# A change to a kernel

A Trainium2 kernel in raw Bass. Each change is traced through the code before it is run; then its result is given, and at the end why.

## The inputs

From the reference program:

~~~python
D_MODEL = 1024
BATCH = 1
SEQ = 512
DEPTH = 2
N_MIXERS = 2
N_CONV = (DEPTH + 1) // 2
N_ATTN = DEPTH // 2
CONV_WIDTH = 31
N_HEADS = 8
HEAD_DIM = D_MODEL // (2 * N_HEADS)
V_DIM = 2 * HEAD_DIM
Q_BLOCK = 128
NUM_BUCKETS = 32
MAX_EXACT = NUM_BUCKETS // 2
MAX_DISTANCE = 128
D_FF = int(math.ceil(8 * D_MODEL / 3 / 256) * 256)
PLE_DIM = 256
EPS = 1e-6
CHUNK = 64
A_HEADS = 8
A_HEAD_DIM = 64
A_WIDTH = A_HEADS * A_HEAD_DIM
IDX_HEADS = 8
IDX_DIM = 64
TOPK_MAX = 256
B_WIDTH = 512
B_GROUPS = 8
SHORT_CONV = 3
C_WIDTH = 512
POOL_WINDOWS = (2, 4, 8, 16)
C_GROUPS = len(POOL_WINDOWS)
C_GROUP_DIM = C_WIDTH // C_GROUPS
D_HEADS = 8
D_NOPE = 64
D_ROPE = 32
D_V = 64
Q_LORA = 384
KV_LORA = 256
ROPE_BASE = 10000.0
D_FF_2 = 2816
FFN_CONV = 3
LN_EPS = 1e-5
RMS_EPS = 1e-6
DN_ALPHA = (2 * DEPTH) ** 0.25
DN_BETA = (8 * DEPTH) ** -0.25
NEG = -1e30
EVEN_IN = sum(EVEN_SIZES)
EVEN_OUT = A_WIDTH + B_WIDTH
ODD_SIZES = (C_WIDTH, Q_LORA, KV_LORA, D_ROPE)
N_ODD = DEPTH // 2
def setup_inputs(seed=0):
    out = dict(first_inputs(seed))
    for name, value in second_inputs(seed + 1).items():
        if name != "x":
            out[name + "_2"] = value
    return out
def setup_inputs(seed=0):
    import zlib
    import numpy as np
    out = dict(_drawn_inputs(seed))
    spreads = {}
    factors = {'attn_lambda_k2': 2.992,
     'ple_norm_g': 3.713,
     'ada_b_2': 3.18,
     'ln_mix_g_2': 3.728,
     'ln_mix_b_2': 3.979,
     'ln_ffn_g_2': 3.982,
     'ln_ffn_b_2': 4.013,
     'q_norm_g_2': 8.0,
     'w_uq_2': 4.317,
     'kv_norm_g_2': 8.0}
    for name, (base, spread) in spreads.items():
        noise = np.random.default_rng([zlib.crc32(name.encode()), seed]).standard_normal(out[name].shape)
        drawn = base * np.exp(spread * noise) if base else spread * noise
        out[name] = __import__('jax').numpy.asarray(drawn.astype(out[name].dtype))
    for name, factor in factors.items():
        out[name] = (out[name] * factor).astype(out[name].dtype)
    return out
~~~

## The kernel

This version passes the check below. Parts that the changes do not touch are left out, as marked.

~~~python
import math
from contextlib import ExitStack
import concourse.bass as bass
import numpy as np
from concourse import mybir
F32 = mybir.dt.float32
F32R = mybir.dt.float32r
ALU = mybir.AluOpType
ACT = mybir.ActivationFunctionType
AX = mybir.AxisListType
P = 128
S = 512
D = 1024
DC = D // P
NB = S // P
FF = 2816
FC = FF // P
HC = FC // 2
CONV = 31
SHIFTS = 4
# ... lines 21 to 27 stand in the diff
BUCKETS = 32
DN_ALPHA = 4 ** 0.25
EPS_RMS, EPS_LN = 1e-6, 1e-5
NEG = -1e30
TAKEN = -3e38
TOPK = 128
QL, KVL, ROPE, NOPE = 384, 256, 32, 64
QK_DIM = NOPE + ROPE
WINDOWS = (2, 4, 8, 16)
RING = 4
# ... lines 38 to 41 left out
QUARTER = P // SHIFTS
SLOT = 2048
HALVES = (slice(0, S // 2), slice(S // 2, S))
# ... lines 45 to 47 left out
PARAM_WIDTHS = [
    ("conv_norm_g", 8), ("conv_b_pw1", 16), ("lambda", 4), ("q_norm_g", 1), ("conv_dw_w", 8 * (CONV - OWN_FROM)), ("conv_tap_rows", SHIFTS * sum(TAP_GROUPS)), ("conv_dw_b", 8),
# ... lines 50 to 61 left out
CONST_WIDTHS = [("ones", P), ("eps", 2), ("zero", 1), ("spread", QUARTER), ("ident", P), ("flip", P), ("ones64", P), ("key_fold", P), ("chunkmask", P),
# ... lines 63 to 78 left out
def plan_slots():
    stages, loads, tiles_after, split_no, width = {}, [], [], [], []
    tiles = splits = 0
    def stage(name, slots, tiles_of_slot, transfers=1):
        nonlocal tiles, splits
        stages[name] = (len(loads), slots, tiles)
        for j in range(slots):
# ... lines 86 to 91 left out
            width.append(HC * P if down else WIDTHS.get(name, SLOT))
# ... lines 93 to 96 left out
    stage("pw1", DC, 2, 2)
# ... lines 98 to 125 left out
    so_far, landed_due = [0] * RING, []
    for k, n in enumerate(loads):
        so_far[k % RING] += 16 * n
        landed_due.append(so_far[k % RING])
    return stages, landed_due, tiles_after, split_no, width, hi_free
class Step:
    def __init__(self, first, counter=None, unroll=0):
        self.first, self.counter, self.unroll = first, counter, unroll
# ... lines 134 to 152 left out
    def next(self, sem, n=1):
# ... lines 154 to 159 left out
        self.engine, self.sem = engine, sem
# ... lines 161 to 177 left out
def build(nc, a, out):
    stages, landed_due, tiles_after, split_no, slot_width, hi_free = plan_slots()
    n_slots = len(slot_width)
    with ExitStack() as ctx:
        place = [-(-nc.sbuf_base // 32) * 32]
        def region(floats, *tensors):
            made = [nc.alloc_sbuf_tensor_at(name, [P, n_], dt, offset=place[0] + 4 * at) for name, at, n_, dt in tensors]
            place[0] += -(-4 * floats // 32) * 32
            return made if len(made) > 1 else made[0]
        def sb(name, width, dt=F32):
            return region(width, (name, 0, width, dt))
        def sem(name):
            return ctx.enter_context(nc.semaphore(name))
        pairs = [region(SLOT, (f"weight_raw{s}", 0, SLOT, F32), (f"weight_lo{s}", 0, SLOT, F32R)) for s in range(RING)]
        raw, w_lo = [r for r, _ in pairs], [l for _, l in pairs]
        hi_ring = [sb(f"weight_hi{s}", SLOT, F32R) for s in range(HI_RING)]
        h = sb("h", DC * S)
        u_hi, u_lo = sb("u_hi", DC * S, F32R), sb("u_lo", DC * S, F32R)
        act, act_hi, act_lo, ahead, hidden = region(FC * S, ("act", 0, FC * S, F32), ("act_hi", 0, HC * S, F32R),
                                            ("act_lo", HC * S, HC * S, F32R), ("ahead", 21 * S + P, P, F32R), ("hidden", 21 * S + 2 * P, P, F32R))
        arena, slopes, *behind_hi = region(8192, ("arena", 0, 8192, F32), ("slopes", 4096, HEADS * P, F32R),
                                           ("behind_hi0", 4096, SLOT, F32R), ("behind_hi1", 4096 + SLOT, SLOT, F32R))
# ... lines 200 to 202 left out
        p_sb, p_lo, p_hi, last_hi = region(4 * S, ("p_sb", 0, 4 * S, F32), ("p_lo", 0, 2 * S, F32R), ("p_hi", 2 * S, 2 * S, F32R),
                                           ("last_hi", 0, SLOT, F32R))
        mod = sb("mod", 96)
        small = sb("small", 64)
        ada_rows = sb("ada_rows", 6 * D // TURN)
        norm_gain, norm_shift = sb("norm_gain", 3 * DC), sb("norm_shift", 3 * DC)
        ps = ctx.enter_context(nc.psum_tensor("ps", [P, 8, S], F32))
        bias_rows = nc.dram_tensor("bias_rows", [HEADS, 640], F32).ap()
        def chunk(t, c, n=1):
            return t[:, c * S:(c + n) * S]
# ... lines 213 to 215 left out
        def w_hi(k):
# ... lines 217 to 220 left out
            return act_hi[:, 0:SLOT] if k == third_wo else hi_ring[k % HI_RING]
# ... lines 222 to 224 left out
        def pcol_at(name, st, f):
            if st.counter is None:
                return pcol(name, f(st.first))
            return par[:, bass.ds(st.at(lambda j: PARAM_AT[name] + f(j)), 1)]
        def chunk_at(t, st, f):
            if st.counter is None:
                return chunk(t, f(st.first))
            return t[:, bass.ds(st.at(lambda j: f(j) * S), S)]
        def const(name, width=None):
            at = CONST_AT[name]
            return con[:, at:at + (width or dict(CONST_WIDTHS)[name])]
# ... lines 236 to 244 left out
        ada_turned = arena[:, D:2 * D]
        ada_slot = [arena[:, (6 + s) * D:(7 + s) * D] for s in range(2)]
        conv_out = arena[:, 0:DC * S]
# ... lines 248 to 274 left out
        PADW = CONV - 1 + S
        SHIFTED = S + SHIFTS * (max(TAP_GROUPS) - 1)
        conv_in = [act[:, i * PADW:(i + 1) * PADW] for i in range(3)]
        side_at = 3 * PADW
        side_acc = [act[:, side_at + i * S:side_at + (i + 1) * S] for i in range(2)]
# ... lines 280 to 282 left out
        shifted = [act[:, shifted_at + i * SHIFTS * SHIFTED:shifted_at + (i + 1) * SHIFTS * SHIFTED] for i in range(2)]
        group_base = [sum(TAP_GROUPS[:c]) for c in range(DC + 1)]
        diagonals = arena[:, DC * S:DC * S + group_base[DC] * P]
        early = arena[:, (DC - 2) * S:(DC - 2) * S + 648]
        side_base = [sum(SIDE_TAPS[:c]) for c in range(DC)]
        side_adds = [sum(SIDE_TAPS[:c]) - c for c in range(DC + 1)]
        side_turns = [(c, t, 1 if t == 0 else t + 2) for c in range(DC) for t in range(SIDE_TAPS[c] - 2)]
        def quarter(j):
            return slice(j * QUARTER, (j + 1) * QUARTER)
        def conv_tile(t):
            return ps[:, t % CONV_BANKS]
        def tap_bank(c):
            return ps[:, 0] if c == DC - 1 else ps[:, 5 - c % 2]
        def tap_weights(c, g, j):
            at = (group_base[c] + g) * P + j * QUARTER
            return diagonals[:, at:at + QUARTER]
        def shifted_part(c, j, at, width):
            return shifted[c % 2][:, j * SHIFTED + at:j * SHIFTED + at + width]
# ... lines 301 to 306 left out
        def distance_rows(g):
            return slice(0, 64) if g % 2 else slice(64, P)
# ... lines 309 to 320 left out
        cond = small[:, 0:8]
        qkv_root, value_root = sum2, small[:, 8:12]
        landed = [sem(f"weights_landed{s}") for s in range(RING)]
        ada_landed = [sem(f"ada_landed{s}") for s in range(2)]
        inputs_landed = sem("inputs_landed")
        x_landed = [sem(f"x_landed{c}") for c in range(DC)]
        par_landed, con_landed = sem("par_landed"), sem("con_landed")
# ... lines 328 to 333 stand in the diff
        bias_stored = sem("bias_stored")
        out_stored = sem("out_stored")
        tile_done = sem("tile_done")
        tile_used = sem("tile_used")
        h_ready = sem("h_ready")
        squared = sem("squared")
        summed = sem("summed")
# ... lines 341 to 376 left out
        side_added = sem("side_added")
        side_used = sem("side_used")
        diagonals_built = sem("diagonals_built")
        shifts_landed = [sem(f"shifts_landed{s}") for s in range(2)]
        pe_taps_done = sem("pe_taps_done")
        pe_taps_used = sem("pe_taps_used")
# ... lines 383 to 426 left out
        def head_rows(h_, width):
            return slice(64 * (h_ % 2), 64 * (h_ % 2) + 64)
        def tok(b):
            return slice(b * P, (b + 1) * P)
        full_half = ps[:, 7, 0:S // 2]
        block = ctx.enter_context(nc.Block())
        @block.sync
        def _(sp):
            n = Tally()
# ... lines 436 to 444 stand in the diff
                    transfer.then_inc(half_landed[j], 16)
            sp.dma_start(con[:, 0:CONSTS_FIRST], a["consts"][:, 0:CONSTS_FIRST]).then_inc(ones_landed, 16)
            sp.dma_start(par[:, 0:PARAMS_FIRST], a["params"][:, 0:PARAMS_FIRST]).then_inc(par_first_landed, 16)
            input_chunk(0)
            half_slot(0, 0)
            input_chunk(1)
# ... lines 451 to 456 left out
            sp.dma_start(par[:, PARAMS_FIRST:], a["params"][:, PARAMS_FIRST:]).then_inc(par_landed, 16)
            def load(name, sources, unroll=4, only=None):
                k0, slots, _ = stages[name]
                def body(st):
                    s = (k0 + st.first) % RING
                    if k0 + st.first >= RING:
                        sp.wait_ge(tile_done, st.at(lambda j: tiles_after[k0 + j - RING]))
                    for dst, src in sources(st, raw[s]):
                        sp.dma_start(dst, src).then_inc(landed[s], 16)
                if only is not None:
                    body(Step(only))
                    return
                run_steps(sp, slots, body, unroll, peel=4)
            def columns(w, st, f, width=256):
                w = w.rearrange("(c p) n -> p c n", p=P)
                if st.counter is None:
                    return w[:, :, f(st.first):f(st.first) + width]
                return w[:, :, bass.ds(st.at(f), width)]
            def k_by(slot, kc, width):
# ... lines 476 to 481 stand in the diff
                        (k_by(slot[:, 0:DC * P], DC, P), columns(wa, st, lambda j: at_a + j * P, P)),
                        (k_by(slot[:, DC * P:], kb, P), columns(wb, st, lambda j: at_b + j * P, P)),
                    ]
                return f
            def ffn(i, gate, up, dn, at_b=0):
                for z, part in enumerate("ab"):
# ... lines 488 to 514 stand in the diff
            ffn(0, a["ffn_w_gate"][0], a["ffn_w_up"][0], a["ffn_w_down"][0])
            load("ple0", pair(a["ple_w_gate"][0], a["ple_w_proj"][0], kb=2))
            w = a["attn_w_qkv"]
            def load_unit(u):
                name = QKV_UNITS[u]
                j = int(name[-1])
                load(name, pair(w, w, j * P, D + j * P) if name.startswith("qk") else plain(w, 2 * D + j * 256))
            def load_bias(hd):
                if hd >= 2:
                    sp.wait_ge(max_done, 2 * NB * (hd - 1))
                sp.dma_start(bias_tab[hd % 2], bass.AP(bias_rows.tensor, hd * 640, [[1, P], [1, S]])).then_inc(bias_landed[hd % 2], 16)
            for u in range(4):
                load_unit(u)
            sp.wait_ge(bias_stored, 16)
            sp.wait_ge(mod_ready, n.next(mod_ready))
# ... lines 530 to 535 left out
            load("wo", plain(a["attn_w_o"]), only=0)
            load("wo", plain(a["attn_w_o"]), only=1)
            load_bias(7)
            load("wo", plain(a["attn_w_o"]), only=2)
            load("wo", plain(a["attn_w_o"]), only=3)
            sp.wait_ge(tile_done, stages["wo"][2] + 1)
            sp.dma_start(p_sb[:, 0:2 * S].rearrange("p (c n) -> p c n", c=2), a["p_t"][1].rearrange("(c p) n -> p c n", p=P)).then_inc(p_landed, 16)
            ffn(1, a["ffn_w_gate"][1], a["ffn_w_up"][1], a["ffn_w_down"][1])
            load("ple1", pair(a["ple_w_gate"][1], a["ple_w_proj"][1], kb=2))
            def load_rows(heads):
                for g in heads:
                    r = distance_rows(g)
                    sp.dma_start(even_q(g)[r], a["position"][r, 0:S]).then_inc(rows_landed, 16)
                    sp.dma_start(even_k(g)[r], a["position"][r, (1 + g) * S:(2 + g) * S]).then_inc(rows_landed, 16)
            load_rows(range(0, HEADS, 2))
            w = a["ev_w_in"]
            load("e_index", plain(w, 1536))
            def key_and_w(st, slot):
                to = slot[:, 0:DC * P].rearrange("p (c n) -> p c n", c=DC)
                wr = w.rearrange("(c p) n -> p c n", p=P)
                return [(to[:, :, 0:72], wr[:, :, 2048:2120]), (to[:, :, 72:P], wr[:, :, 2048:2048 + P - 72])]
            load("e_keyw", key_and_w)
            sp.wait_ge(mod_ready, n.next(mod_ready))
            sp.dma_start(slopes_raw, a["late"][:, 0:HEADS * P]).then_inc(tables_landed, 16)
            load("e_qk", plain(w, 0))
            sp.wait_ge(scores_ready, 8 * HEADS + 3 * HEADS)
            load_rows(range(1, HEADS, 2))
            load("e_v", plain(w, 1024))
            load("e_conv", pair(w, w, 2632, 3144))
            load("e_gate", plain(w, 2120))
            load("e_out", plain(a["ev_w_out"]))
            sp.wait_ge(tile_done, stages["e_out"][2] + 1)
            sp.dma_start(rope_tab, a["late"][:, HEADS * P:]).then_inc(tables_landed, 16)
            ffn(2, a["ffn_w_up2"][0], a["ffn_w_up2"][0], a["ffn_w_down2"][0], at_b=FF)
            load("o_in", plain(a["od_w_in"]))
            load("o_uq", plain(a["w_uq"], 0, 3))
            load("o_ukv", lambda st, slot: [(k_by(slot, 2, D), a["w_ukv"].rearrange("(c p) n -> p c n", p=P))])
            load("o_pool", lambda st, slot: [(k_by(slot, 4, P), a["pool_w"].rearrange("g c d -> c g d"))])
            load("o_out", plain(a["od_w_out"]))
            ffn(3, a["ffn_w_up2"][1], a["ffn_w_up2"][1], a["ffn_w_down2"][1], at_b=FF)
            for z, cols in enumerate(HALVES):
                for c in (range(DC), (0, 1, 2, 3, 4, 6, 7, 5))[z]:
                    if c < ACT_OUT[z]:
                        sp.wait_ge(h_out, ACT_OUT[0] * z + c + 1)
                    else:
                        sp.wait_ge(h_out_dve, (DC - ACT_OUT[0]) * z + c - ACT_OUT[z] + 1)
                    sp.dma_start(out[c * P:(c + 1) * P, cols], chunk(h, c)[:, cols]).then_inc(out_stored, 16)
            sp.wait_ge(out_stored, 2 * 16 * DC)
        @block.tensor
        def _(pe):
# ... lines 586 to 588 left out
            def slot_of(name, st):
# ... lines 590 to 592 left out
                return w_hi(k), w_lo[k % RING]
            def raw_slot(name, j=0):
                k = stages[name][0] + j
                pe.wait_ge(landed[k % RING], landed_due[k])
                return raw[k % RING]
# ... lines 598 to 614 left out
            def stage_gemm(name, x=(xu, xu), kc=(DC, DC), wait=True, behind=None, order=range(DC), stat=None, drain=False, fill=0, begun=None, free=None):
                t0 = stages[name][2]
                cols = plain_cols if name in PLAIN else pair_cols
                last = stages[name][1] - 1
                def drained():
                    w = slot_of(name, Step(last))
                    banks = [open_tile(t0, Step(last), 2, i) for i in range(2)]
# ... lines 622 to 681 left out
                rest(name, body, (last if drain or seam is not None else last + 1) - first, first)
                if drain:
                    drained()
                if seam is not None:
                    w = slot_of(name, Step(last))
# ... lines 687 to 747 left out
            def chunk_sums(c0, c1):
                for c in range(c0, c1):
                    pe.wait_ge(h_ready, c + 1)
                    pe.matmul(ps[:, 4], ones, chunk(conv_out, c), start=c == 0, stop=False)
# ... lines 752 to 762 left out
            def mean_stat(s, z):
                cols = HALVES[z]
# ... lines 765 to 776 left out
            def variance_stat(s, z):
                cols = HALVES[z]
# ... lines 779 to 786 left out
            def token_halves(s, w_of, x, kc):
# ... lines 788 to 790 left out
                def part(j, z, bank):
                    cols = HALVES[z]
# ... lines 793 to 805 left out
            def behind_seam(name, behind=None):
# ... lines 807 to 811 left out
                for z, cols in enumerate(HALVES):
                    for at, (j, k) in enumerate(first_ahead if z else in_turn):
# ... lines 814 to 860 left out
            def attention(kind, behind_first=None):
# ... lines 862 to 869 left out
                def out_ahead(first, last):
# ... lines 871 to 877 left out
                    for q in range(first, last):
# ... lines 879 to 954 left out
            def qkv_attention():
# ... lines 956 to 991 left out
                def score_pairs(g, blocks):
# ... lines 993 to 997 left out
                    for b in blocks:
# ... lines 999 to 1005 left out
                        for comp in range(2):
                            r = slice(64 * comp, 64 * comp + 64)
# ... lines 1008 to 1023 left out
                def weigh(g):
# ... lines 1025 to 1029 left out
                    for kc in range(NB):
                        mm = pe.matmul(ps[:, 7, kc * P:S], v_sb[:, kc * D + g * P:kc * D + (g + 1) * P], probs_t("diff", g, kc),
                                       start=kc == 0, stop=kc == NB - 1)
                    mm.then_inc(o_done, 1)
                def head_sums(g):
# ... lines 1035 to 1039 left out
                    lower, upper = slice(0, 64), slice(64, P)
                    for t, bank, rows_of in ((0, 6, (lower, upper)), (1, 3, (upper, lower))):
                        for r in (lower, upper):
                            to = rows_of[0] if r is lower else rows_of[1]
                            mm = pe.matmul(ps[to, bank], ones[r, 0:64], sq[t][r], start=True, stop=True)
# ... lines 1045 to 1115 left out
            def keep_at_work(count, bank):
                for _ in range(count):
                    pe.matmul(bank, ones, con[:, 0:S], start=True, stop=True)
# ... lines 1119 to 1130 left out
            def pe_taps(c):
                pe.wait_ge(shifts_landed[c % 2], 16 * SHIFTS * (c // 2 + 1))
                pe.wait_ge(diagonals_built, c + 1)
                if 2 <= c < DC - 1:
                    pe.wait_ge(pe_taps_used, c - 1)
                for g in range(TAP_GROUPS[c]):
                    for j in range(SHIFTS):
# ... lines 1138 to 1143 stand in the diff
                        pe.wait_ge(tile_used, BANKS + t - CONV_BANKS + 1)
                    return conv_tile(t)
                k0 = stages["pw1"][0]
                def high_passes(j, i, k):
                    w = pair_cols((w_hi(k0 + j), w_lo[j]), i, k)
                    hi, lo = xu(k)
                    pe.matmul(conv_tile(2 * j + i), w[0], hi, start=k == 0, stop=False)
# ... lines 1151 to 1182 left out
                for c in range(1, DC):
# ... lines 1184 to 1188 left out
                    w = slot_of("pw1", Step(c))
                    for i in range(2):
                        if c == 1 and i == 0:
                            continue
                        if c >= 2 and i == 1:
                            pe_taps(c - 2)
# ... lines 1195 to 1201 left out
                        mm.then_inc(tile_done, 1)
                    if c == 1:
                        bias_products()
                    if c == 2:
                        pe.wait_ge(bias_sb, 1)
                        pe.wait_ge(con_landed, 16)
# ... lines 1208 to 1214 stand in the diff
            pe.wait_ge(tile_used, BANKS + stages["pw2"][2])
            keep_at_work(6, ps[:, 2])
            stage_gemm("pw2", drain=True, fill=2)
            for i in range(2):
                for part in "ab":
                    stage_gemm(f"up{i}{part}", wait=part == "a", stat=rms_stat if part == "a" else None)
# ... lines 1221 to 1235 left out
            def qk_steps(steps):
                t0 = stages["e_qk"][2]
                for s in steps:
# ... lines 1239 to 1244 left out
                    mm = product(ps[:, (t0 + 2 * j + i) % BANKS], plain_cols((w_hi(no), w_lo[no % RING]), i, k), xu(k), k == 0, k == DC - 1)
# ... lines 1246 to 1255 left out
            for b in range(1, NB):
                for hd in range(HEADS):
                    if item >= 4:
                        pe.wait_ge(relu_used, item - 3)
                    r = slice(64 * (hd % 2), 64 * (hd % 2) + 64)
# ... lines 1261 to 1348 left out
        def _(dve):
# ... lines 1350 to 1373 left out
            def ln_apply(src):
# ... lines 1375 to 1383 left out
                link(dve.scalar_tensor_tensor(var, var, 1.0 / D, rinv[1], ALU.mult, ALU.subtract))
# ... lines 1385 to 1387 left out
                def centre(c):
                    link(dve.scalar_tensor_tensor(chunk(src, c), ps[:, 4], -1.0 / D, chunk(src, c), ALU.mult, ALU.add))
# ... lines 1390 to 1401 left out
            def seam(s, gate, first):
# ... lines 1403 to 1409 left out
                def add(c, tile, cols, done):
                    hc, bank, by = chunk(h, c)[:, cols], tile[:, cols], mod[:, gate + c:gate + c + 1]
                    if first:
                        link(dve.tensor_scalar(bank, bank, by, None, ALU.mult))
                        dve.scalar_tensor_tensor(hc, hc, DN_ALPHA, bank, ALU.mult, ALU.add).then_inc(done, 1)
                    else:
                        dve.scalar_tensor_tensor(hc, bank, by, hc, ALU.mult, ALU.add).then_inc(done, 1)
                def half_add(c, z):
                    if z == 0:
                        dve.wait_ge(half_tile, 2 * s + c - (DC - 3))
                        add(c, ps[:, (t0 + c - 2) % BANKS], HALVES[0], h_half)
                    else:
                        dve.wait_ge(tile_done, t0 + c + 1)
                        add(c, ps[:, (t0 + c) % BANKS], HALVES[1], tile_used)
                def variance(z):
                    v = var[:, HALVES[z]]
                    dve.wait_ge(mean_sq, 2 * s + z + 1)
                    dve.wait_ge(var_half, 2 * s + z + 1)
                    link(dve.scalar_tensor_tensor(v, v, 1.0 / D, rinv[1][:, HALVES[z]], ALU.mult, ALU.subtract))
                    dve.tensor_scalar(v, v, 0.0, None, ALU.max).then_inc(var_ok, 1)
                def centre(z, chunks):
                    cols = HALVES[z]
                    dve.wait_ge(mean_neg, 2 * s + z + 1)
                    for c in chunks:
                        x = chunk(h, c)[:, cols]
                        link(dve.scalar_tensor_tensor(x, ps[:, 4, cols], -1.0 / D, x, ALU.mult, ALU.add), 0 if c == chunks[-1] else 1)
                def scale(c, z):
                    x = chunk(h, c)[:, HALVES[z]]
                    if c >= DC // 2:
                        dve.wait_ge(centred_half, 8 * s + 4 * z + c - DC // 2 + 1)
                    dve.tensor_tensor(x, x, root[:, HALVES[z]], ALU.mult).then_inc(xn_half, 1)
                def low(c, z):
                    cols = HALVES[z]
                    dve.wait_ge(hi_half, 16 * s + 8 * z + c + 1)
                    dve.tensor_tensor(chunk(u_lo, c)[:, cols], full_half, chunk(u_hi, c)[:, cols].bitcast(F32), ALU.subtract).then_inc(x_half, 1)
                def operand_low(c, z):
                    if c % 2 == 0:
# ... lines 1447 to 1449 left out
                        link(dve.tensor_scalar(full_half, chunk(h, c)[:, HALVES[z]], norm_gain[:, at:at + 1], norm_shift[:, at:at + 1], ALU.mult, ALU.add))
                    low(c, z)
                def finish(c, z):
                    x = chunk(h, c)[:, HALVES[z]]
                    dve.wait_ge(xn_half, 16 * s + 8 * z + c + 1)
                    dve.tensor_scalar(x, x, pcol("ln_ffn_g", DC + c), pcol("ln_ffn_b", DC + c), ALU.mult, ALU.add).then_inc(h_out_dve, 1)
                for c in range(DC - 2):
                    dve.wait_ge(tile_done, t0 + c + 1)
                    add(c, ps[:, 4 + c if first and c < 2 else (t0 + c) % BANKS], slice(0, S), tile_used)
                    dve.wait_ge(tile_used, BANKS + t0 + c + 1)
                    for k, x in enumerate((chunk(h, c), sq[c % 2])):
                        to = (sum1, sum2)[k] if c == DC - 3 else sum_in[k]
                        if k:
                            dve.wait_ge(squared, q0 + c + 1)
                        if c == 0:
                            link(dve.tensor_copy(to, x))
                        else:
                            link(dve.tensor_tensor(to, sum_in[k], x, ALU.add))
# ... lines 1468 to 1520 left out
            def mixer_gains():
                for i, (name, at, sh) in enumerate((("ln_mix", 0, 24), ("ln_ffn", 0, 48), ("ln_mix", DC, 72))):
                    cut_ = slice(i * DC, (i + 1) * DC)
# ... lines 1524 to 1529 left out
            def residual(name, bias=None, gate=None, sums=True, scaled=False, gain=None, between=None):
# ... lines 1531 to 1536 left out
                def body(st):
# ... lines 1538 to 1540 left out
                    if ln:
                        g = mod[:, gate + st.first:gate + st.first + 1] if st.counter is None else \
                            mod[:, bass.ds(st.at(lambda j: gate + j), 1)]
# ... lines 1544 to 1582 left out
            def ada_step(layer, st, jj):
                first = jj(st.first)
                s = first % 4
                for kk in range(2):
                    dve.wait_ge(ada_landed[kk], st.at(lambda j: 16 * (layer * 24 + jj(j) + 1)))
                    by = cond[:, 2 * s + kk:2 * s + kk + 1]
                    for z, acc in enumerate(ada_acc):
# ... lines 1590 to 1595 left out
                if s == 3:
                    folded = lambda k: st.at(lambda j: layer * 12 + (jj(j) - s) // 4 * 2 + k)
                    for z, acc in enumerate(ada_acc):
# ... lines 1599 to 1607 left out
                    else:
                        rows = ada_rows[:, bass.ds(st.at(lambda j: (jj(j) - s) // 4 * TURN), TURN)]
# ... lines 1610 to 1636 left out
            def up_conv_stage(i, layer, part):
# ... lines 1638 to 1641 left out
                def body(st):
                    link.step(st)
                    par_ = st.first % 2
                    tiles = [(act_tmp[par_], z), (rinv[par_], FC + z)]
# ... lines 1646 to 1652 left out
                    dve.sem_inc(h_ready, 1)
# ... lines 1654 to 1871 left out
            for i in range(3):
                link(dve.memset(conv_in[i][:, 0:CONV - 1], 0.0))
# ... lines 1874 to 1897 left out
            t0 = stages["pw1"][2]
# ... lines 1899 to 1902 left out
            def square_sum(c):
                dve.wait_ge(squared, q0 + c + 1)
                if c == 0:
                    link(dve.tensor_copy(ps[:, 7], sq[0]))
                else:
                    link(dve.tensor_tensor(sum2 if c == DC - 2 else ps[:, 7], ps[:, 7], sq[c % 2], ALU.add))
                dve.sem_inc(summed, 1)
                if c == DC - 2:
                    dve.sem_inc(sums_ready, 1)
# ... lines 1912 to 1915 left out
            def conv_gate(c):
                bank = conv_tile(2 * c)
                dve.wait_ge(act_done, a0 + c + 1)
                if c >= 3:
                    dve.wait_ge(pe_taps_done, c - 2)
                    dve.wait_ge(side_ready, side_base[c - 2])
                link(dve.scalar_tensor_tensor(conv_in[c % 3][:, CONV - 1:], bank, pcol("conv_b_pw1", c),
                                              act_tmp[c % 2], ALU.add, ALU.mult))
                dve.sem_inc(tile_used, 2)
                dve.sem_inc(conv_in_ready, 1)
            def conv_taps(c):
                cin = conv_in[c % 3]
                taps = range(PE_TAPS[c], CONV - SIDE_TAPS[c])
                tap = lambda t: pcol("conv_dw_w", c * (CONV - OWN_FROM) + t - OWN_FROM)
                own, y = (ps[:, 6], ps[:, 3]), chunk(conv_out, c)
                for k, t in enumerate(taps):
                    x, acc = cin[:, t:t + S], own[k % 2]
                    last = t == taps[-1]
                    if k < 2:
                        link(dve.tensor_scalar(acc, x, tap(t), None, ALU.mult), 1)
                    else:
                        link(dve.scalar_tensor_tensor(y if last else acc, x, tap(t), acc, ALU.mult, ALU.add), 0 if last else 1)
                    if k == (3 if c == DC - 1 else len(taps) - 3) and c:
# ... lines 1939 to 1948 stand in the diff
                link(dve.tensor_tensor(tap_bank(c), tap_bank(c), chunk(conv_out, c), ALU.add))
                dve.wait_ge(side_added, side_adds[c + 1])
                link(dve.tensor_tensor(chunk(conv_out, c), tap_bank(c), side_acc[c % 2], ALU.add))
                dve.sem_inc(side_used, 1)
                dve.sem_inc(pe_taps_used, 1)
                dve.sem_inc(h_ready, 1)
            dve.wait_ge(rinv_done, n.next(rinv_done))
            conv_scale(0)
            conv_gate(0)
            bias_input()
            dve.wait_ge(par_landed, 16)
            for c in range(DC):
                conv_taps(c)
# ... lines 1962 to 1970 stand in the diff
            for i in range(2):
                if i == 0:
                    dve.wait_ge(bias_stored, 16)
                for part in "ab":
                    up_stage(i, part)
                    if part == "a":
# ... lines 1977 to 2161 left out
        def _(pool):
            inverses = [0]
            def low_halves(name, first, last):
                k0 = stages[name][0]
                def body(st):
                    j = first + st.first
                    at = lambda x: k0 + first + x
                    r, width = (k0 + j) % RING, slot_width[k0 + j]
                    pool.wait_ge(w_rounded, st.at(lambda x: split_no[at(x)]))
                    parts = 1 if name in ("pw1", "pw2") else 2
                    for z in range(parts):
                        cols = slice(z * width // parts, (z + 1) * width // parts)
                        low_part = pool.tensor_tensor(w_lo[r][:, cols], raw[r][:, cols], w_hi(k0 + j)[:, cols].bitcast(F32),
                                                      ALU.subtract)
                    low_part.then_inc(w_ready, 1)
                run_steps(pool, last - first, body, 4)
            def centre_conv():
                pool.wait_ge(mean_copied, 1)
                for c in range(DC // 2, DC):
                    pool.tensor_tensor(chunk(conv_out, c), chunk(conv_out, c), sum1, ALU.add).then_inc(centred, 1)
            def centre(s):
                for z, cols in enumerate(HALVES):
# ... lines 2184 to 2193 left out
            def side_sums(c):
                sums = side_acc[c % 2], side_second
                for q, (of, t, i) in enumerate(side_turns):
# ... lines 2197 to 2199 left out
                    if t >= 2:
                        pool.wait_ge(side_added, side_adds[c] + t - 1)
                    pool.tensor_tensor(sums[t % 2], sums[t % 2], side_prod[q % 3], ALU.add).then_inc(side_added, 1)
                pool.wait_ge(side_added, side_adds[c] + SIDE_TAPS[c] - 2)
                pool.tensor_tensor(sums[0], sums[0], sums[1], ALU.add).then_inc(side_added, 1)
            def build_diagonals(c):
                n_, at = TAP_GROUPS[c] * SHIFTS, PARAM_AT["conv_tap_rows"] + SHIFTS * group_base[c]
                pool.tensor_tensor(diagonals[:, group_base[c] * P:group_base[c + 1] * P].rearrange("p (t n) -> p t n", t=n_),
                                   const("spread").unsqueeze(1).to_broadcast([P, n_, QUARTER]),
                                   par[:, at:at + n_].unsqueeze(2).to_broadcast([P, n_, QUARTER]), ALU.mult).then_inc(diagonals_built, 1)
            for j in range(2):
                for z, (rounded, low_done) in enumerate(((first_rounded, first_low), (w_rounded, w_ready))):
# ... lines 2212 to 2217 left out
                    for q in range(2 * z, 2 * z + 2):
                        cols = slice(q * SLOT // 4, (q + 1) * SLOT // 4)
                        low = pool.tensor_tensor(w_lo[j][:, cols], raw[j][:, cols], w_hi(j)[:, cols].bitcast(F32), ALU.subtract)
                    low.then_inc(low_done, 1)
            for c in range(DC):
                if c < DC - 2:
                    low_halves("pw1", c + 2, c + 3)
# ... lines 2225 to 2233 left out
            for name, (_, slots, _) in stages.items():
                if name in UNSPLIT or name in ("pw1", "pw2"):
# ... lines 2236 to 2269 left out
        def _(sc):
# ... lines 2271 to 2287 left out
            def split(k):
                st, f = (Step(0), lambda _: k) if isinstance(k, int) else k
                slot = f(st.first)
                if slot >= n_slots or split_no[slot] == 0:
                    return
                if slot >= HI_RING:
                    sc.wait_ge(tile_done, st.at(lambda j: hi_free[f(j)]))
                sc.wait_ge(landed[slot % RING], st.at(lambda j: landed_due[f(j)]))
                width = slot_width[slot]
                sc.activation(w_hi(slot)[:, 0:width], raw[slot % RING][:, 0:width], ACT.Copy).then_inc(w_rounded, 1)
# ... lines 2298 to 2306 left out
            def residual(name, ln, per=2, gain=None):
# ... lines 2308 to 2341 left out
                if gain is not None:
                    link.begin(0)
                    sc.wait_ge(stat_done, n.next(stat_done))
                    inverse_root(ps[:, 4], 1.0 / D, eps_rms, rinv[0])
# ... lines 2346 to 2348 left out
            def inverse_root(src, scale, eps, to, done=rinv_done, mark=None, root=None):
                link(sc.activation(to, src, ACT.Ln, bias=eps, scale=scale))
                if mark is not None:
                    sc.sem_inc(mark, 1)
                sc.activation(to if root is None else root, to, ACT.Exp, scale=-0.5).then_inc(done, 1)
            def ln(eps, src, func, gain, shift):
                link.begin(0)
                sc.wait_ge(stat_done, n.next(stat_done))
                sc.activation(rinv[1], ps[:, 4], ACT.Square, scale=1.0 / D).then_inc(mean_done, 1)
                sc.activation(sum1, ps[:, 4], ACT.Copy, scale=-1.0 / D).then_inc(mean_copied, 1)
# ... lines 2359 to 2369 left out
            def seam(s):
# ... lines 2371 to 2385 left out
                def mean(z):
                    cols = HALVES[z]
                    sc.wait_ge(stat_half, 2 * s + z + 1)
                    sc.activation(rinv[1][:, cols], ps[:, 4, cols], ACT.Square, scale=1.0 / D).then_inc(mean_sq, 1)
                    sc.activation(sum1[:, cols], ps[:, 4, cols], ACT.Copy, scale=-1.0 / D).then_inc(mean_neg, 1)
# ... lines 2391 to 2491 left out
            def conv_taps(i, layer, part):
# ... lines 2493 to 2499 left out
                def body(st):
# ... lines 2501 to 2506 left out
                    sc.wait_ge(h_ready, st.at(lambda j: h0 + j + 1))
# ... lines 2508 to 2512 left out
            def attention(kind, beside):
# ... lines 2514 to 2521 left out
                def exponential(g, b):
                    sc.wait_ge(max_done, n.next(max_done))
                    at, to = 4 * (g % 2) + b, probs(kind, g, 0, b)
                    logits, sign = (to, -1.0) if kind == "dsa" else (ps[:, 4 + b, 0:(b + 1) * P], 1.0)
                    sc.activation(to, logits, ACT.Exp, bias=nmax[:, at:at + 1], scale=sign, accum_out=rowsum[:, at:at + 1]).then_inc(exp_done, 1)
# ... lines 2527 to 2553 left out
            def qkv_attention():
# ... lines 2555 to 2560 left out
                def exps(g, blocks):
                    if blocks[0] == 0 and g > 0:
                        sc.wait_ge(inv_done, g)
                    for b in blocks:
                        for comp in range(2):
                            i = 4 * comp + b
                            to = probs("diff", g, comp, b)
                            sc.wait_ge(max_done, n.next(max_done))
                            sc.activation(to, to, ACT.Exp, bias=nmax[:, i:i + 1], scale=-1.0, accum_out=rowsum[:, i:i + 1]).then_inc(exp_done, 1)
# ... lines 2570 to 2641 left out
            def split_half(slot, z):
                cols = slice(z * SLOT // 2, (z + 1) * SLOT // 2)
                if z:
                    sc.wait_ge(landed[slot], landed_due[slot])
                else:
                    sc.wait_ge(half_landed[slot], 16)
                sc.activation(w_hi(slot)[:, cols], raw[slot][:, cols], ACT.Copy).then_inc(w_rounded if z else first_rounded, 1)
# ... lines 2649 to 2665 left out
            inverse_root(ps[:, 4], 1.0 / D, eps_rms, rinv[0])
            split_half(1, 1)
            s0 = n.take(summed, DC - 1)
            def conv_square(c):
                sc.wait_ge(h_ready, n.next(h_ready))
                if c >= 2:
                    sc.wait_ge(summed, s0 + c - 1)
                sc.activation(sq[c % 2], chunk(conv_out, c), ACT.Square).then_inc(squared, 1)
            for c in range(DC):
# ... lines 2675 to 2679 left out
                if c < DC - 1:
                    split_after("pw1", Step(c))
                sc.wait_ge(conv_in_ready, c + 1)
                for i in range(SIDE_TAPS[c]):
                    tap = pcol("conv_dw_w", (c + 1) * (CONV - OWN_FROM) - SIDE_TAPS[c] + i)
                    x = conv_in[c % 3][:, CONV - SIDE_TAPS[c] + i:CONV - SIDE_TAPS[c] + i + S]
                    if i == 0:
                        if c >= 2:
                            sc.wait_ge(side_used, c - 1)
                        sc.activation(side_acc[c % 2], x, ACT.Identity, bias=pcol("conv_dw_b", c), scale=tap).then_inc(side_ready, 1)
                        continue
                    if i == 2:
                        if c:
                            sc.wait_ge(side_added, side_adds[c])
# ... lines 2694 to 2696 left out
                    if q >= 3:
                        of, t, _ = side_turns[q - 3]
                        sc.wait_ge(side_added, side_adds[of] + t + 1)
# ... lines 2700 to 2706 left out
            split_after("pw1", Step(DC - 1))
            conv_square(DC - 1)
            ln(eps_rms, conv_out, ACT.Silu, lambda c: pcol("conv_ln_g", c), lambda c: pcol("conv_ln_b", c))
            sc.activation(cond, par[:, PARAM_AT["c"]:PARAM_AT["c"] + DC], ACT.Silu).then_inc(cond_ready, 1)
            residual("pw2", False, gain=("ffn_norm_g", 0))
            for i in range(2):
# ... lines 2713 to 2771 left out
                inverse_root(ps[:, 4], 1.0 / D, eps_rms, qkv_root, done=token_root)
# ... lines 2773 to 2781 left out
            for t in range(8):
                bank, to = tile_ready(Step(0), lambda _: stages["e_qk"][2] + t), even_q if t < 4 else even_k
                for r in range(2):
                    rows = slice(64 * r, 64 * r + 64)
                    sc.activation(to(2 * (t % 4) + r)[rows], bank[rows], ACT.Copy, scale=64 ** -0.5 if t < 4 else 1.0).then_inc(tile_used if r else even_copied, 1)
# ... lines 2787 to 2864 left out
def constant_arrays():
# ... lines 2866 to 2875 left out
    cols = [np.ones((P, P), np.float32), np.full((P, 1), EPS_RMS, np.float32), np.full((P, 1), EPS_LN, np.float32),
            np.zeros((P, 1), np.float32), np.repeat(np.eye(QUARTER, dtype=np.float32), SHIFTS, axis=0), ident, ident[::-1], ones64, key_fold, chunkmask, ahead,
# ... lines 2878 to 2893 left out
    position = np.ascontiguousarray(np.concatenate([query_rows, key_rows.reshape(P, -1)], axis=1))
# ... lines 2895 to 2903 left out
def kernel(**inputs):
# ... lines 2905 to 2907 left out
    def feature_columns(v):
        return np.reshape(v, (-1, P)).T
    def taps_last(w):
        return np.reshape(w, (w.shape[0], -1, P)).transpose(2, 1, 0).reshape(P, -1)
    def tap_rows(w):
        turned = np.reshape(w, (CONV, DC, SHIFTS, QUARTER))
        rows = [turned[SHIFTS * g:SHIFTS * (g + 1), c].transpose(2, 0, 1).reshape(P, SHIFTS) for c in range(DC) for g in range(TAP_GROUPS[c])]
        return np.concatenate(rows, axis=1)
    def twice(v):
        return np.concatenate([v.reshape(-1), v.reshape(-1)])[:, None]
# ... lines 2918 to 2925 left out
    for i, name in enumerate(("q1", "k1", "q2", "k2")):
# ... lines 2927 to 2936 left out
        "ln_mix_g": feature_columns(x["ln_mix_g_2"]), "ln_mix_b": feature_columns(x["ln_mix_b_2"]),
        "ln_ffn_g": feature_columns(x["ln_ffn_g_2"]), "ln_ffn_b": feature_columns(x["ln_ffn_b_2"]),
        "ev_conv_w": taps_last(x["ev_conv_w_2"][0]), "pool_scale": feature_columns(x["pool_scale_2"]),
        "lat_g": np.concatenate([feature_columns(x["q_norm_g_2"]), feature_columns(x["kv_norm_g_2"])], axis=1),
        "ffn_conv_w": np.concatenate([taps_last(x["ffn_conv_w_2"][i]) for i in range(2)], axis=1),
    }
    arrays = {
# ... lines 2944 to 2950 stand in the diff
        "ada_w": x["ada_w_2"], "ev_w_in": x["ev_w_in_2"][0], "ev_w_out": x["ev_w_out_2"][0],
        "od_w_in": odd_in, "pool_w": x["pool_w_2"][0], "w_uq": turned_last(x["w_uq_2"][0].reshape(QL, HEADS, QK_DIM)).reshape(QL, HEADS * P),
        "w_ukv": x["w_ukv_2"][0], "od_w_out": x["od_w_out_2"][0],
        "ffn_w_up2": x["ffn_w_up_2"], "ffn_w_down2": x["ffn_w_down_2"],
        **constant_arrays(),
    }
    nc = bacc.Bacc("TRN2", target_bir_lowering=False, num_devices=1)
# ... lines 2958 to 2961 left out
    out = nc.dram_tensor("out_t", (D, S), F32, kind="ExternalOutput").ap()
# ... lines 2963 to 2965 left out
~~~

## The check

Each version is built for the chip and then run in the instruction-level simulator with its race detector on. The run must end, and the outputs must be finite and agree with the reference within bounds. A version can fail by a data race, a semaphore race, a deadlock, NaN or inf, wrong values, a read of memory that it has not written, or a refusal by the build. The simulator fills memory that was never written with NaN and refuses most reads of bytes that still belong to an earlier tile.

## Change 1, to the kernel above

~~~diff
--- before.py
+++ after.py
@@ -21,7 +21,7 @@
 TAP_GROUPS = (3, 3, 4, 3, 4, 3, 3, 4)
 PE_TAPS = tuple(SHIFTS * g for g in TAP_GROUPS)
 OWN_FROM = min(PE_TAPS)
-SIDE_TAPS = (7, 7, 7, 7, 7, 7, 7, 5)
+SIDE_TAPS = (7, 7, 7, 7, 7, 7, 7, 6)
 PLE = 256
 HEADS = 8
 LAMBDA_INIT = 0.8 - 0.6 * math.exp(-0.3)
@@ -328,6 +328,7 @@
         par_first_landed, ones_landed = sem("par_first_landed"), sem("ones_landed")
         half_landed = [sem(f"half_landed{s}") for s in range(2)]
         conv_scaled = sem("conv_scaled")
+        last_shifts_landed = [sem(f"last_shifts_landed{z}") for z in range(2)]
         p_landed = sem("p_landed")
         bias_landed = [sem(f"bias_landed{s}") for s in range(2)]
         tables_landed, tables_rounded = sem("tables_landed"), sem("tables_rounded")
@@ -436,9 +437,8 @@
             def input_chunk(c):
                 sp.dma_start(chunk(h, c), a["x_t"][c * P:(c + 1) * P]).then_inc(x_landed[c], 16)
             def half_slot(j, z):
-                w = a["conv_w_pw1"].rearrange("(c p) n -> p c n", p=P)
-                to = raw[j][:, z * DC * P:(z + 1) * DC * P].rearrange("p (c n) -> p c n", c=DC)
-                transfer = sp.dma_start(to, w[:, :, z * D + j * P:z * D + (j + 1) * P])
+                cols = slice(z * DC * P, (z + 1) * DC * P)
+                transfer = sp.dma_start(raw[j][:, cols], a["conv_w_pw1"][j][:, cols])
                 if z:
                     transfer.then_inc(landed[j], 32)
                 else:
@@ -476,6 +476,8 @@
                 return slot[:, 0:kc * width].rearrange("p (c n) -> p c n", c=kc)
             def plain(w, at=0, kc=DC, width=256):
                 return lambda st, slot: [(k_by(slot, kc, width), columns(w, st, lambda j: at + j * width, width))]
+            def in_slots(w):
+                return lambda st, slot: [(slot[:, z * DC * P:(z + 1) * DC * P], w[st.first][:, z * DC * P:(z + 1) * DC * P]) for z in range(2)]
             def pair(wa, wb, at_a=0, at_b=0, kb=DC):
                 def f(st, slot):
                     return [
@@ -488,27 +490,30 @@
                     first = z * HC * P
                     load(f"up{i}{part}", pair(gate, up, first, at_b + first))
                     load(f"down{i}{part}", plain(dn[first:first + HC * P], 0, HC, P))
-            load("pw1", pair(a["conv_w_pw1"], a["conv_w_pw1"], 0, D), only=2)
+            load("pw1", in_slots(a["conv_w_pw1"]), only=2)
             sp.dma_start(con[:, CONSTS_FIRST:], a["consts"][:, CONSTS_FIRST:]).then_inc(con_landed, 16)
             sp.dma_start(early[0:BUCKETS, 0:HEADS], a["rel_bias"]).then_inc(inputs_landed, 16)
             sp.dma_start(early[0:BUCKETS + 1, 8:648], a["bucket_of"]).then_inc(inputs_landed, 16)
-            load("pw1", pair(a["conv_w_pw1"], a["conv_w_pw1"], 0, D), only=3)
+            load("pw1", in_slots(a["conv_w_pw1"]), only=3)
             def shift_copies(c):
                 width = S + SHIFTS * (TAP_GROUPS[c] - 1)
                 sp.wait_ge(conv_in_ready, c + 1)
                 if c >= 2:
                     sp.wait_ge(pe_taps_done, c - 1)
-                for j in range(SHIFTS):
-                    channels = conv_in[c % 3][quarter(j), 0:width]
-                    moved = bass.AP(channels.tensor, channels.offset, [[FC * S, QUARTER], [1, SHIFTS], [1, width]])
-                    sp.dma_start(shifted_part(c, j, 0, width), moved).then_inc(shifts_landed[c % 2], 16)
+                middle = width - S // 2
+                for first, last in ((0, middle), (middle, width)) if c == DC - 1 else ((0, width),):
+                    for j in range(SHIFTS):
+                        channels = conv_in[c % 3][quarter(j), first:last]
+                        moved = bass.AP(channels.tensor, channels.offset, [[FC * S, QUARTER], [1, SHIFTS], [1, last - first]])
+                        done = shifts_landed[c % 2] if c < DC - 1 else last_shifts_landed[first > 0]
+                        sp.dma_start(shifted_part(c, j, first, last - first), moved).then_inc(done, 16)
             for c in range(DC):
                 shift_copies(c)
                 if c == 1:
                     sp.wait_ge(bias_sb, 1)
                     sp.dma_start(bias_rows, act[0:HEADS, 20 * S:20 * S + 640]).then_inc(bias_stored, 16)
                 if c < DC - RING:
-                    load("pw1", pair(a["conv_w_pw1"], a["conv_w_pw1"], 0, D), only=c + RING)
+                    load("pw1", in_slots(a["conv_w_pw1"]), only=c + RING)
                 else:
                     load("pw2", plain(a["conv_w_pw2"]), only=c - RING)
             sp.dma_start(p_sb[:, 0:2 * S].rearrange("p (c n) -> p c n", c=2), a["p_t"][0].rearrange("(c p) n -> p c n", p=P)).then_inc(p_landed, 16)
@@ -1138,6 +1143,16 @@
                         mm = pe.matmul(tap_bank(c)[quarter(j)], tap_weights(c, g, j), shifted_part(c, j, SHIFTS * g, S),
                                        start=g == 0, stop=g == TAP_GROUPS[c] - 1)
                 mm.then_inc(pe_taps_done, 1)
+            def last_taps():
+                c = DC - 1
+                pe.wait_ge(diagonals_built, DC)
+                for z, cols in enumerate(HALVES):
+                    pe.wait_ge(last_shifts_landed[z], 16 * SHIFTS)
+                    for g in range(TAP_GROUPS[c]):
+                        for j in range(SHIFTS):
+                            mm = pe.matmul(tap_bank(c)[quarter(j), cols], tap_weights(c, g, j), shifted_part(c, j, SHIFTS * g + z * S // 2, S // 2),
+                                           start=g == 0, stop=g == TAP_GROUPS[c] - 1)
+                mm.then_inc(pe_taps_done, 1)
             def conv_slots():
                 def conv_bank(t):
                     if t >= CONV_BANKS:
@@ -1208,7 +1223,8 @@
                 pe_taps(DC - 2)
                 pe.wait_ge(pe_taps_used, DC - 2)
                 chunk_sums(0, DC - 1)
-                pe_taps(DC - 1)
+                keep_at_work(1, ps[:, 2])
+                last_taps()
             conv_slots()
             pe.wait_ge(pe_taps_used, DC - 1)
             ln_stat(chunk(conv_out, DC - 1), lambda: pe.wait_ge(h_ready, DC), True)
@@ -1939,10 +1955,12 @@
                         conv_finish(c - 1)
                     if k == 2 and c >= 2:
                         square_sum(c - 2)
-                if c == DC - 1:
-                    square_sum(c - 1)
+                    if k == 6 and c == DC - 1:
+                        square_sum(c - 1)
                 if c < DC - 1:
                     conv_scale(c + 1)
+                if c == DC - 2:
+                    conv_gate(c + 1)
                 link(dve.tensor_tensor(y, own[len(taps) % 2], y, ALU.add))
             def conv_finish(c):
                 dve.wait_ge(pe_taps_done, c + 1)
@@ -1962,9 +1980,15 @@
                 if c == 0:
                     bias_copies()
                     dve.wait_ge(con_landed, 16)
-                if c < DC - 1:
+                if c < DC - 2:
                     conv_gate(c + 1)
-            conv_finish(DC - 1)
+            y = chunk(conv_out, DC - 1)
+            dve.wait_ge(side_added, side_adds[DC])
+            link(dve.tensor_tensor(y, y, side_acc[(DC - 1) % 2], ALU.add))
+            dve.wait_ge(pe_taps_done, DC)
+            link(dve.tensor_tensor(y, tap_bank(DC - 1), y, ALU.add))
+            dve.sem_inc(pe_taps_used, 1)
+            dve.sem_inc(h_ready, 1)
             link.begin(0)
             ln_apply(conv_out)
             residual("pw2", bias="conv_b_pw2", gain=("ffn_norm_g", 0))
@@ -2944,7 +2968,7 @@
         "params": np.ascontiguousarray(np.concatenate([packed[name] for name, _ in PARAM_WIDTHS], axis=1)),
         "x_t": np.ascontiguousarray(x["x"][0].T), "p_t": np.ascontiguousarray(x["p"][:, 0].transpose(0, 2, 1)),
         "rel_bias": x["rel_bias"],
-        "conv_w_pw1": x["conv_w_pw1"][0], "conv_w_pw2": x["conv_w_pw2"][0],
+        "conv_w_pw1": x["conv_w_pw1"][0].reshape(DC, P, 2, DC, P).transpose(3, 1, 2, 0, 4).reshape(DC, P, SLOT), "conv_w_pw2": x["conv_w_pw2"][0],
         "attn_w_qkv": x["attn_w_qkv"][0], "attn_w_o": x["attn_w_o"][0],
         "ffn_w_gate": x["ffn_w_gate"], "ffn_w_up": x["ffn_w_up"], "ffn_w_down": x["ffn_w_down"],
         "ple_w_gate": x["ple_w_gate"], "ple_w_proj": x["ple_w_proj"],
~~~

### Trace

1. Hunks in order.
   - SIDE_TAPS[7] goes from 5 to 6. This moves side_turns, side_base, side_adds and the DVE tap range of chunk 7.
   - Two semaphores are added, `last_shifts_landed`.
   - `half_slot` and `in_slots` read pw1 weights laid out by slot, into raw[0..3].
   - `shift_copies(7)` is cut in two column parts, written to shifted[1].
   - `last_taps` writes bank 0 by halves, and `keep_at_work(1, ps[:, 2])` stands before it.
   - `square_sum(6)` moves into the tap loop at k == 6.
   - `conv_gate(7)` moves into `conv_taps(6)`, ahead of its closing add.
   - `conv_finish(7)` is replaced by inline adds on chunk 7 of conv_out, without the `side_used` increment.
   - The host array `conv_w_pw1` becomes [8, 128, 2048].

2. Side taps. For c = 7, PE_TAPS is 4*4 = 16, so DVE takes `range(16, 25)`, 9 taps, and ACT takes 25..30.
   - The ACT source starts at CONV-6+i = 25+i. Its parameter is `8*19 - 6 + i`, and with OWN_FROM = 12 that is tap 25+i of chunk 7. All 31 taps are covered once.
   - side_turns for c = 7 has t = 0..3 with i = 1, 3, 4, 5, and i = 2 goes to the second sum.
   - Pool increments four times, then once more: 5 = SIDE_TAPS-1, which matches side_adds[8] - side_adds[7] = 6-1. The final Pool wait is side_adds[7]+4, the four adds just made.
   - The waits in the Pool lines left out cannot be read. The printed counts all derive from SIDE_TAPS.

3. DVE accumulators with 9 taps. k = 8 is last and folds own[0] into y. The closing add takes own[9 % 2] = own[1], last written at k = 7. This is the other partial sum, so the parity is right.

4. Weight layout. The original is [1024, 2048], reshaped (kc, p, z, j, n) and transposed (3,1,2,0,4) to (j, p, z, kc, n). Slot j, partition p, column z*1024+kc*128+n therefore holds w[kc*128+p, z*1024+j*128+n].
   - The old `to` view put "(c n)" at z*DC*P from column z*D + j*P, which is the same element.
   - `in_slots` yields two transfers of 16, and pw1 was declared with 2 transfers, so landed_due stays 32 per load.
   - `half_slot` keeps 16 on half_landed and 32 on landed. `st.first` is the integer given by `only`, so plain indexing works for slots 2..7.

5. Shift copies for c = 7. width = 512+4*3 = 524 and middle = 268.
   - The first part fills columns 0..267, the second 268..523.
   - The largest source column is 268+3+255 = 526, inside PADW = 542.
   - `channels.offset` carries `first`, and the destination starts at `first` too, so the shift stays aligned.
   - Each part posts 4*16 = 64 on its own semaphore, and PE waits for exactly 64. A full count means all four landed.
   - Half 0 reads up to 12+256 = 268, exclusive, which is all in part 0. Half 1 reads 256..523, and PE has waited for both parts by then.
   - Overwriting shifted[1] needs chunk 5's taps done: `sp.wait_ge(pe_taps_done, c - 1)` is 6, which is chunks 0..5.
   - For c ≤ 6 the waits 64*(c//2+1) still match; shifts_landed[1] reaches 192 after chunks 1, 3, 5.

6. Accumulation bits in bank 0. For each half, g runs outside j, so four groups are open at once, each in its own 32-partition quadrant. The Trainium skill's PSUM page says `first_mm` clears the bank × quadrants written, bits only. Half 0 is finished (g = 3) before half 1 starts, so clearing its bits leaves its data intact. Nothing accumulates onto half 0 afterwards.
   - Could an older reader of bank 0 remain? Its last conv tile was consumed by `conv_scale(7)`, ahead of `conv_gate(7)` on DVE, and the shift copies wait conv_in_ready 8 after that. This is ordered.
   - PE moves straight into bank 0, and DVE reads it only after pe_taps_done 8, incremented by the very last matmul.

7. `keep_at_work(1, ps[:, 2])`. Does bank 2 still hold something unread? CONV_BANKS is not printed; banks 3..7 serve own, taps and sums, so at most three remain, and with three, tile 14 sits in bank 2.
   - Its last reader is `conv_gate(7)`, now inside `conv_taps(6)`.
   - PE arrives after `chunk_sums(0, DC - 1)`, which waits h_ready 7. That increment is made by `conv_finish(6)` at k == 3 of `conv_taps(7)`, later on DVE than the linked gate instruction.
   - con was awaited at c == 2. The order holds.

8. Earlier `conv_gate(7)`. It writes conv_in[1], formerly chunk 4.
   - It waits pe_taps_done 5 (so chunk 4's copies were consumed) and side_ready side_base[5] (ACT reads of chunks 0..4). DVE's own reads of chunk 4 are past.
   - `conv_taps(6)` uses conv_in[0].
   - Could the moved wait close a cycle? It hops over one instruction, y += own, which raises no semaphore another engine is shown to wait on. Everything act_done 8 can need was already issued.
   - The link on the last tap has lag 0, so own and y are complete before the gate and the add. The loop's `c < DC - 2` gates chunks 1..6, so chunk 7 is gated exactly once.

9. `square_sum(6)` at k == 6. It waits squared q0+7, so conv_square(6), which needs h_ready 7 (given at k == 3) and summed s0+5.
   - square_sum(0..5) precede it, the fifth at k == 2 of this call.
   - The old place was only three DVE steps later, and taps 7 and 8 release nobody. Nine taps do reach k == 6.
   - It touches bank 7, sq[0] and sum2, while the taps use banks 6 and 3. No clash.

10. Final adds. y is complete after the linked closing add. `side_added` side_adds[8] means side_acc[1] is final, then y += bank 0 after pe_taps_done 8. Each add has one PSUM operand at most.
    - pe_taps_used reaches 8 and h_ready 8, as before.
    - The missing side_used increment would be the eighth; the printed waiter asks at most c-1 = 6, which conv_finish(0..5) supply. No other waiter is printed.
    - ACT conv_square(7) waits summed s0+6, reached with square_sum(5).

11. Weighing. Coverage, counts and orders agree at each changed place. What stays unseen is the total of semaphores (two more) and any hidden waiter on `side_used` or `shifts_landed`. The riskiest new access is the filler matmul into bank 2 over tile 14; `pe.wait_ge(h_ready, c + 1)` in chunk_sums closes it, because the gate lies ahead of that increment. The forecast is a pass.

Verdict before the run: it passes the check (chance of passing: 88 in 100).

### Result

The version passed the check. It also gave the right result on a Trainium2 chip.

## Why change 1 passed

A near version failed with a semaphore race:

~~~text
SemaphoreRace: PE (I-1383) waits for semaphore $186 shifts_landed1 >= 256, which can be met by SP (I-170) (incremented it to 208), SP (I-171) (incremented it to 224), SP (I-172) (incremented it to 240), SP (I-173) (incremented it to 256) and also by SP (I-174) (incremented it to 272), SP (I-175) (incremented it to 288), SP (I-176) (incremented it to 304), SP (I-177) (incremented it to 320): on hardware the wait may pass after either.
~~~

From that version to this one:

~~~diff
--- before.py
+++ after.py
@@ -329,4 +329,5 @@
         half_landed = [sem(f"half_landed{s}") for s in range(2)]
         conv_scaled = sem("conv_scaled")
+        last_shifts_landed = [sem(f"last_shifts_landed{z}") for z in range(2)]
         p_landed = sem("p_landed")
         bias_landed = [sem(f"bias_landed{s}") for s in range(2)]
@@ -505,5 +506,6 @@
                         channels = conv_in[c % 3][quarter(j), first:last]
                         moved = bass.AP(channels.tensor, channels.offset, [[FC * S, QUARTER], [1, SHIFTS], [1, last - first]])
-                        sp.dma_start(shifted_part(c, j, first, last - first), moved).then_inc(shifts_landed[c % 2], 16)
+                        done = shifts_landed[c % 2] if c < DC - 1 else last_shifts_landed[first > 0]
+                        sp.dma_start(shifted_part(c, j, first, last - first), moved).then_inc(done, 16)
             for c in range(DC):
                 shift_copies(c)
@@ -1146,5 +1148,5 @@
                 pe.wait_ge(diagonals_built, DC)
                 for z, cols in enumerate(HALVES):
-                    pe.wait_ge(shifts_landed[c % 2], 16 * SHIFTS * (c // 2 + 1 + z))
+                    pe.wait_ge(last_shifts_landed[z], 16 * SHIFTS)
                     for g in range(TAP_GROUPS[c]):
                         for j in range(SHIFTS):
~~~

The weak place is the cut of chunk 7's shift copies into two column parts, with PE starting on the first part while the second is still in flight.

In the near version both parts incremented `shifts_landed[c % 2]`. Chunks 1, 3 and 5 leave `shifts_landed1` at 3 × 64 = 192. PE's first wait was `16 * SHIFTS * (c // 2 + 1 + z)` = 256. The message lists SP I-170 to I-173 (208 to 256), the first part, and also I-174 to I-177 (272 to 320), the second. Nothing orders the two sets before that wait, so increments from the second part can fill the count while first-part bytes are missing.

The rule comes from the message, and the Trainium skill's DMA page backs it: a DMA's engines finish independently, and two DMAs in flight on one semaphore can pass a wait early. Its advice is one semaphore per slot in flight.

Here `done = shifts_landed[c % 2] if c < DC - 1 else last_shifts_landed[first > 0]` gives each part its own count, and `pe.wait_ge(last_shifts_landed[z], 16 * SHIFTS)` asks for all 64 of it. Only the full sum of that part's four copies meets the wait. The version passed in the simulator and gave the right result on a chip.

The trace in hindsight. The forecast was right. Step 5 decided it: 64 on each part's own semaphore, PE waiting for exactly 64, and half 0 reading only columns below 268. It did not say what sharing one semaphore would break.

Step 1 is false in "This moves side_turns, side_base, side_adds": `side_base` sums `SIDE_TAPS[:c]` for c up to 7, so it never includes the changed `SIDE_TAPS[7]` and does not move.

Step 7 inferred the unprinted `CONV_BANKS`; steps 2, 8 and 10 leaned on left-out Pool and ACT lines. The pass settles for the simulator the doubts of step 11, the semaphore total and hidden waiters on `side_used` or `shifts_landed`. The chip run adds a right result there.

To carry over. When a group of DMAs is split so that the consumer starts on the first part, check that a part ordered neither after the first part's increments nor after the consumer's first wait cannot raise the semaphore that wait counts.
